# A change to a kernel

A Trainium2 kernel in raw Bass for eight cores. Each change is traced through the code before it is run; then its result is given, and at the end why.

## The inputs

From the reference program:

~~~python
D_MODEL = 4096
BATCH = 4
SEQ = 2048
DEPTH = 1
DEC_BATCH = 128
DEC_SEQ = 4
PAST_LEN = 16384
PAGE_SIZE = 128
N_MEM = 256
D_POOL = 3 * D_MODEL // 8
D_CONV = 3 * D_MODEL // 8
D_XATTN = D_MODEL - D_POOL - D_CONV
N_XHEADS = 4
XHEAD_DIM = D_XATTN // N_XHEADS
POOL_WINDOWS = (2, 4, 8, 16)
N_POOL_GROUPS = len(POOL_WINDOWS)
POOL_GROUP = D_POOL // N_POOL_GROUPS
POOL_STATE = max(POOL_WINDOWS) - 1
CONV_WIDTH = 31
CONV_STATE = CONV_WIDTH - 1
D_IN = 2 * D_POOL + 3 * D_CONV + 2 * D_XATTN
EPS = 1e-6
kernel_name = "pool_conv_memory_hybrid_step"
def setup_inputs(seed: int = 0) -> dict:
    key = jax.random.key(seed)
    ks = jax.random.split(key, 24)
    f32 = jnp.float32
    nrm = lambda k, shape, scale: jax.random.normal(k, shape, f32) * scale
    return {
        "x_prompt": nrm(ks[0], (BATCH, SEQ, D_MODEL), 1.0),
        "mem_prompt": nrm(ks[1], (BATCH, N_MEM, D_MODEL), 1.0),
        "x_sample": nrm(ks[2], (DEC_BATCH, DEC_SEQ, D_MODEL), 1.0),
        "cache_mem_k": nrm(ks[3], (DEPTH, DEC_BATCH, N_MEM, N_XHEADS, XHEAD_DIM), 1.0),
        "cache_mem_v": nrm(ks[4], (DEPTH, DEC_BATCH, N_MEM, N_XHEADS, XHEAD_DIM), 1.0),
        "state_pool": nrm(ks[5], (DEPTH, DEC_BATCH, POOL_STATE, D_POOL), 1.0),
        "state_conv": nrm(ks[6], (DEPTH, DEC_BATCH, CONV_STATE, D_CONV), 0.5),
        "norm_g": 1.0 + nrm(ks[7], (DEPTH, D_MODEL), 0.02),
        "mem_norm_g": 1.0 + nrm(ks[8], (DEPTH, D_MODEL), 0.02),
        "w_in": nrm(ks[9], (DEPTH, D_MODEL, D_IN), D_MODEL ** -0.5),
        "w_mem_k": nrm(ks[10], (DEPTH, D_MODEL, D_XATTN), D_MODEL ** -0.5),
        "w_mem_v": nrm(ks[11], (DEPTH, D_MODEL, D_XATTN), D_MODEL ** -0.5),
        "w_pool": nrm(ks[12], (DEPTH, N_POOL_GROUPS, POOL_GROUP, POOL_GROUP), POOL_GROUP ** -0.5),
        "pool_scale": 1.0 + nrm(ks[13], (DEPTH, D_POOL), 0.02),
        "w_dw": nrm(ks[14], (DEPTH, CONV_WIDTH, D_CONV), CONV_WIDTH ** -0.5),
        "b_dw": nrm(ks[15], (DEPTH, D_CONV), 0.01),
        "conv_ln_g": 1.0 + nrm(ks[16], (DEPTH, D_CONV), 0.02),
        "conv_ln_b": nrm(ks[17], (DEPTH, D_CONV), 0.01),
        "w_pw": nrm(ks[18], (DEPTH, D_CONV, D_CONV), D_CONV ** -0.5),
        "w_out": nrm(ks[19], (DEPTH, D_MODEL, D_MODEL), D_MODEL ** -0.5),
        "final_norm_g": 1.0 + nrm(ks[20], (D_MODEL,), 0.02),
    }
~~~

## The kernel

This version passes the check below. Parts that the changes do not touch are left out, as marked.

~~~python
import contextlib
import collections
import numpy as np
import concourse.bass as bass
import concourse.mybir as mybir
from concourse.bass_utils import run_bass_kernel_spmd
F32 = mybir.dt.float32
BF16 = mybir.dt.bfloat16
AF = mybir.ActivationFunctionType
ALU = mybir.AluOpType
AX = mybir.AxisListType
NCORES = 8
D = 4096
NPR = 1024
NH = 32
NS = 64
NT = NPR + NH + NS
W = NPR + NS
EPS = 1e-6
POOLW = (2, 4, 8, 16)
C_G, C_MG, C_PSC, C_BDW, C_LNG, C_LNB, C_WDW, C_INV, C_END = 0, 32, 64, 76, 88, 100, 112, 484, 548
# ... lines 22 to 38 left out
    ("u", 9, (8,), 291), ("gg", 10, (), 294), ("vv", 10, (), 304), ("u", 10, (), 309), ("u", 11, (), 313), ("ga", 9, (), 316),
    ("ga", 10, (9,), 325), ("gg", 11, (10,), 334), ("vv", 11, (), 343), ("ga", 11, (), 348), ("mix", 11, (), 348),
    ("q", 0, (), 356), ("q", 1, (), 366), ("q", 2, (), 376), ("q", 3, (), 384), ("q", 4, (), 384), ("st", 0, (), 384),
    ("q", 5, (), 384), ("q", 6, (), 384), ("q", 7, (), 384),
)
SCORES = [("s", j // 3) if j % 3 == 1 else ("p", j - (j + 1) // 3) for j in range(12)]
# ... lines 45 to 51 stand in the diff
FINISH = {PLACE[7, t] + (1 if t < 7 else 0): t for t in range(8)}
FINISH[PLACE[7, 9]] = 8
FT = (0, 1, 2, 3, 4, 5, 6)
WO_AT = (10, 11, 12, 0, 1, 2, 3, 4, 5, 6, 7, 8, 9, 10, 0, 1, 2, 3, 4, 5, 6, 8, 9, 10, 7, 0, 1, 2, 3, 4, 5, 6)
WO_ORDER = tuple(range(20)) + (20, 21, 24, 22, 23, 25, 26, 27, 28, 29, 30, 31)
# ... lines 57 to 60 left out
        self.sem, self.known, self.by = sem, known, by
        self.n, self.found = 0, {}
    def up(self, *name):
        assert not name or name not in self.found or self.by > 1, name
        self.n += self.by
        self.found[name] = self.n
        return self.by
    def at(self, *name):
        return self.by if self.known is None else self.known[name]
def build_program(known=None):
    nc = bass.Bass("TRN2", target_bir_lowering=False)
    def din(name, shape):
        return nc.dram_tensor(name, list(shape), F32, kind="ExternalInput").ap()
    def dout(name, shape):
        return nc.dram_tensor(name, list(shape), F32, kind="ExternalOutput").ap()
# ... lines 76 to 91 left out
    y_d = dout("y", [W, D])
# ... lines 93 to 98 left out
    with contextlib.ExitStack() as st:
        ntile = [0]
        def at(name, off, shape, dt):
            ntile[0] += 1
            size = int(np.prod(shape)) * (4 if dt is F32 else 2)
            assert off % 32 == 0 and BASE + off + size <= TOP, (name, off, size, TOP - BASE)
            return nc.alloc_sbuf_tensor_at("%s_%d" % (name, ntile[0]), [128] + list(shape), dt, offset=BASE + off)
        HT = at("HT", 0, [32, NT], BF16)
        HTS = 32 * NT * 2
# ... lines 108 to 110 left out
        IDB = at("IDB", o + 2208, [128], BF16)
        NST = at("NST", o + 2720, [36], F32)
        R = o + 2880
        R_SS = R + 26112
# ... lines 115 to 117 left out
        R_EA = R + 99200
# ... lines 119 to 126 left out
        EU = at("EU", R_AT, [EUW], F32)
        TW = [at("TW", R_AT + 5440 * (1 + i), [EUW], F32) for i in range(2)]
        SGt = at("SGt", R_AT + 10880, [W], F32)
        PL = [at("PL", R_AT + 16320 + 2176 * i, [W], BF16) for i in range(3)]
        WP = at("WP", R_AT + 22848, [3, 384], BF16)
# ... lines 132 to 136 left out
        HM = at("HM", R_YB + 21760, [32, 256], BF16)
        KST = [at("KST", R_END, [256], F32), at("KST", R_YB + 38144, [256], F32)]
        XT = [at("XT", R, [D], F32), at("XT", R + 16384, [D], F32), at("XT", R_AT + 512, [D], F32)]
        XN = [at("XN", R_YB + 4352, [D], BF16), at("XN", R_YB + 13056, [D], BF16)]
# ... lines 141 to 143 left out
        QC = at("QC", R + 78336, [1, W], BF16)
        Q = [QA[:, c, :] for c in range(5)] + [QB[:, 0, :], QB[:, 1, :], QC[:, 0, :]]
        MU = at("MU", R_EA, [W], F32)
        RS = at("RS", R_EA + 4352, [W], F32)
        ONF = at("ONF", R_END, [128], F32)
        LNX = [at("LNX", R_SS + 2176 * LN_ORDER.index(j), [W], BF16) for j in range(12)]
        CCB = [at("CCB", R + 52224 + 2176 * j, [W], BF16) for j in range(12)]
        c_off = [R + 80512] + [R_Q + 2176 * c for c in range(5)] + [R_HI, R_LO]
        CCC = [at("CCC", c_off[c], [W], BF16) for c in range(8)]
        SGB = at("SGB", R + 82688, [W], F32)
        KT = at("KT", R_EA, [8, 256], BF16)
        PB = at("PB", R_EA + 4096, [4, 256], BF16)
# ... lines 156 to 158 left out
        VB = at("VB", R_SS, [2, 1024], BF16)
        SGC = [at("SGC", R_SS + 4096 + 4352 * i, [W], F32) for i in range(2)]
        w_off = [8192 * i for i in range(8)] + [R_SS + 8192 * i for i in range(3)] + [HTS, HTS + 8192]
        WO = [at("wo", off, [8, 512], BF16) for off in w_off]
        XY = [at("XY", off, [512], F32) for off in [R_EA + 2048 * i for i in range(4)] + [R + 82688, R + 84736, 65536, 67584]]
        JK = at("JK", 65536 + 4096, [512], BF16)
        SSQ = at("SSQ", 65536 + 5120, [9, 8], F32)
        SP2 = at("SP2", 65536 + 5568, [8], F32)
        R2 = at("R2", 65536 + 5440, [32], F32)
        MH = at("MH", R + 112256, [128], F32)
        YF = [at("YF", R_SS + 4096 * i, [1024], F32) for i in range(6)]
        FG = at("FG", HTS, [D], F32)
        YC = [at("YC", HTS + 16384 + 4096 * i, [1024], F32) for i in range(2)]
        YQ = [at("YQ", off, [512], F32) for off in (R + 78336, R - 2880)]
        CC = CCA + CCB + CCC
        PZ = [st.enter_context(nc.psum_tensor("pz%d" % i, [128, 1024], F32)) for i in range(3)]
        PS = [st.enter_context(nc.psum_tensor("ps%d" % i, [128, 512], F32)) for i in range(2)]
        PZ16 = [t.bitcast(BF16) for t in PZ]
        PS16 = [t.bitcast(BF16) for t in PS]
        PO = [PZ[i // 2][:, (i % 2) * 512:(i % 2) * 512 + 512] for i in range(6)] + [PS[i][:, :] for i in range(2)]
        TB = [(PZ16[b // 2][:, (b % 2) * 1024:(b % 2) * 1024 + 1024] if b < 6 else PS16[b - 6][:, 0:1024])
              .rearrange("p (k n) -> p k n", k=8) for b in range(8)]
        counts = {}
        def count(name, by):
            counts[name] = Count(st.enter_context(nc.semaphore(name)), None if known is None else known[name], by)
            return counts[name]
        pe, act, dve = count("pe_done", 1), count("act_done", 1), count("dve_done", 1)
        consts_in, ident_in = [count("consts_in%d" % i, 16) for i in range(2)], count("ident_in", 16)
        x_in = [count("x_in%d" % i, 16) for i in range(3)]
        w_loaded = [count("w_in%d" % i, 16) for i in range(NSLOT)]
        wp_in, kt_in, vb_in, fg_in = (count(n, 16) for n in ("wp_in", "kt_in", "vb_in", "fg_in"))
        esa_in, eus_in = count("esa_in", 16), count("eus_in", 16)
        css_out, pss_out, psp_out = count("css_out", 16), count("pss_out", 16), count("psp_out", 16)
        csp_out = [count("csp_out%d" % i, 16) for i in range(2)]
        kst_out = [count("kst_out%d" % i, 16) for i in range(2)]
        y_parked = [count("y_parked%d" % i, 16) for i in range(3)]
        y_back = [count("y_back%d" % i, 16) for i in range(3)]
        wo_in = [count("wo_in%d" % i, 16) for i in range(13)]
        xr_in = [count("xr_in%d" % i, 16) for i in range(8)]
# ... lines 198 to 204 stand in the diff
        last_z, last_s = [None] * 3, [None] * 2
        jobs = []
        def hold(job, z=None, s=None):
            jobs.append(job)
            if z is not None:
# ... lines 210 to 250 left out
        after = {}
        def note(what):
            after.setdefault(len(LOADS) - 1 + NSLOT, []).append(what)
        for kind, i, mixes, _ in MAIN:
            if kind == "k":
                LOADS += [("mk", 2 * i + h) for h in range(2)]
            elif kind == "v":
                LOADS += [("mv", 4 * i + h) for h in range(4)]
            elif kind in FIRST:
# ... lines 260 to 276 left out
        holder = dict(enumerate(po_before))
        queue = collections.deque(sorted(range(8), key=lambda i: jobs.index(po_before[i])))
        bank, bank_before = [], []
        for n, bt in enumerate(ORDER):
            bank.append(queue.popleft())
            bank_before.append(holder[bank[n]])
            holder[bank[n]] = n
            if bt not in HELD:
                queue.append(bank[n])
        def home(n):
            b, t = ORDER[n]
            if (b, t) in HELD:
                return PO[bank[n]]
            if (b, t) not in KEPT:
                return XY[n % 8][:]
            return YC[b // 2][:, 512 * (b % 2):512 * (b % 2) + 512] if b < 4 else YQ[b - 4][:]
        def col(c):
            return CS[:, c:c + 1]
        TILES = [(x_d[128 * i:min(NT, 128 * i + 128), :], min(NT - 128 * i, 128)) for i in range(9)]
        TILES += [(mem_d[0:128, :], 128), (mem_d[128:256, :], 128)]
        SEGS = ((0, 512), (512, 1024), (1024, W))
# ... lines 298 to 303 stand in the diff
                n = LOAD[what]
                tensor.wait_ge(w_loaded[n % NSLOT].sem, w_loaded[n % NSLOT].at(n))
                return slots[n % NSLOT][0:128, 0:k * (2048 // k if k != 12 else 128)].rearrange("p (k n) -> p k n", k=k)
            def z_free(job):
                b = z_before[job]
# ... lines 309 to 316 left out
            def transposes(i, half, banks):
                rows = TILES[i][1]
# ... lines 319 to 323 left out
                for q, b in zip(qs, banks):
                    if 0 < i < 9:
                        tensor.wait_ge(dve.sem, dve.at("ht", i - 1, q))
                    elif i >= 9 and half == 1:
                        tensor.wait_ge(dve.sem, dve.at("ht", i, q + 2))
                    for k in range(8):
                        kc = q * 8 + k
                        ins = tensor.transpose(out=TB[b][:, k, 0:rows], in_=XN[i % 2][0:rows, kc * 128:(kc + 1) * 128],
                                               identity=IDB[0:rows, 0:rows])
                    ins.then_inc(pe.sem, pe.up("tr", i, q))
            def piece(kind, u, p, half):
                view = slot_view(("in", 2 * FIRST[kind] + half), 16)
                tensor.wait_ge(dve.sem, dve.at("ht", 2 * p + 1, 1))
                for k in range(16):
                    kc = half * 16 + k
                    ins = tensor.matmul(PZ[u][:, p * 256:p * 256 + 256], lhsT=view[:, k, :], rhs=HT[:, kc, p * 256:p * 256 + 256],
                                        start=kc == 0, stop=kc == 31)
                return ins
            def unit(kind, i, middle=None):
# ... lines 343 to 345 left out
                for half in range(2):
                    what = ("in", 2 * (FIRST[kind] + i) + half)
                    view = slot_view(what, 16)
                    for k in range(16):
# ... lines 350 to 356 left out
                        for sg, c in todo:
                            if sg < 2:
                                ins = tensor.matmul(PZ[z][:, sg * 512:sg * 512 + 512], lhsT=view[:, c % 16, :],
                                                    rhs=HT[:, c, sg * 512:sg * 512 + 512], start=c == 0, stop=c == 31)
                            else:
                                ins = tensor.matmul(PS[s][:, 0:NT - lo], lhsT=view[:, c % 16, :], rhs=HT[:, c, lo:NT],
                                                    start=c == 0, stop=c == 31)
                    ins.then_inc(pe.sem, pe.up("used", LOAD[what]))
            def mix(j):
# ... lines 366 to 371 left out
                for cc in range(3):
                    for sg, (a, b) in enumerate(SEGS):
                        out = PZ[z][:, a:b] if sg < 2 else PS[s][:, 0:NS]
                        ins = tensor.matmul(out, lhsT=WP[:, cc, dj * 128:(dj + 1) * 128], rhs=PL[cc][:, a:b], start=cc == 0, stop=cc == 2)
                ins.then_inc(pe.sem, pe.up("mix", j))
            def k_unit(c):
                z = zs["k", c]
                z_free(("k", c))
                for half in range(2):
                    view = slot_view(("mk", 2 * c + half), 16)
                    for k in range(16):
                        kc = half * 16 + k
                        ins = tensor.matmul(PZ[z][:, 0:256], lhsT=view[:, k, :], rhs=HM[:, kc, :], start=kc == 0, stop=kc == 31)
                    ins.then_inc(pe.sem, pe.up("used", LOAD["mk", 2 * c + half]))
            def v_unit(v):
                z = zs["v", v]
                z_free(("v", v))
                for q in range(4):
                    view = slot_view(("mv", 4 * v + q), 8)
                    for k in range(8):
                        kc = q * 8 + k
                        for m in range(2):
                            ins = tensor.matmul(PZ[z][:, m * 512:m * 512 + 256], lhsT=HM[:, kc, m * 128:(m + 1) * 128],
                                                rhs=view[:, k, :], start=kc == 0, stop=kc == 31)
                    ins.then_inc(pe.sem, pe.up("used", LOAD["mv", 4 * v + q]))
            def stats():
                tensor.wait_ge(dve.sem, dve.at("ones"))
                for n, src in enumerate((SS, QS)):
# ... lines 400 to 402 left out
                    for sg, (a, b) in enumerate(SEGS):
                        out = PZ[z][:, a:b] if sg < 2 else PS[s][:, 0:NS]
                        ins = tensor.matmul(out, lhsT=ONF[:], rhs=src[:, a:b], start=True, stop=True)
                    ins.then_inc(pe.sem, pe.up("st", n))
            def probs_transposed(j):
# ... lines 408 to 411 left out
                for h in range(4):
                    for mc in range(2):
                        ins = tensor.transpose(out=tv[:, 2 * h + mc, :], in_=PB[:, h, mc * 128:(mc + 1) * 128], identity=IDB[:])
                ins.then_inc(pe.sem, pe.up("tr2", j))
            def scores(j):
# ... lines 417 to 420 left out
                if kind == "p":
# ... lines 422 to 424 left out
                    for h in range(4):
                        for ec in range(2):
                            c = 2 * h + ec
                            ins = tensor.matmul(PZ[z][:, h * 256:(h + 1) * 256], lhsT=Q[c][:, i * 128:(i + 1) * 128], rhs=KT[:, c, :],
# ... lines 429 to 432 left out
                for h in range(4):
                    for ec in range(2):
                        c = 2 * h + ec
                        for jj in range(4):
                            s_ = 4 * i + jj
                            w0 = NPR + (4 * s_ if s_ < 8 else 4 * s_ - 28)
                            ins = tensor.matmul(PZ[z][32 * jj:32 * jj + 32, h * 256:(h + 1) * 256], lhsT=Q[c][:, w0:w0 + 32],
# ... lines 440 to 444 left out
            def pv_sample(q, h):
# ... lines 446 to 449 left out
                for jj in range(2 * h, 2 * h + 2):
                    s_ = 4 * q + jj
                    view = slot_view(("cv", s_), 2)
                    for c in range(8):
                        for mc in range(2):
                            o_ = c * 16 + 4 * jj - 8 * h
                            ins = tensor.matmul(PZ[z][:, o_:o_ + 4], lhsT=view[:, mc, c * 128:(c + 1) * 128],
                                                rhs=PTS[:, 2 * (c // 2) + mc, 4 * s_:4 * s_ + 4], start=mc == 0, stop=mc == 1)
                    ins.then_inc(pe.sem, pe.up("used", LOAD["cv", s_]))
            def pv_prompt(c):
# ... lines 460 to 462 left out
                for mc in range(2):
                    for sg in range(2):
                        ins = tensor.matmul(PZ[z][:, sg * 512:(sg + 1) * 512], lhsT=VB[:, mc, c * 128:(c + 1) * 128],
# ... lines 466 to 477 left out
            for u, kind in enumerate(("gg", "vv")):
                for half in range(2):
                    what = ("in", 2 * FIRST[kind] + half)
                    view = slot_view(what, 16)
                    for k in range(16):
                        kc = half * 16 + k
                        ins = tensor.matmul(PS[u][:, 0:NT - NPR], lhsT=view[:, k, :], rhs=HT[:, kc, NPR:NT], start=kc == 0, stop=kc == 31)
# ... lines 485 to 513 left out
            for j in range(12):
# ... lines 515 to 523 left out
                for kc in range(12):
                    for sg, (a, b) in enumerate(SEGS):
                        out = PZ[z][:, a:b] if sg < 2 else PS[s][:, 0:NS]
                        ins = tensor.matmul(out, lhsT=view[:, kc, :], rhs=LNX[kc][:, a:b], start=kc == 0, stop=kc == 11)
                ins.then_inc(pe.sem, pe.up("used", LOAD["pw", j]))
# ... lines 529 to 542 left out
            def quarters(n, b, t, qs):
                to = OT[t][0]
                for q in qs:
# ... lines 546 to 549 left out
                    for k in range(8):
                        kc = 8 * q + k
                        ins = tensor.matmul(PO[bank[n]], lhsT=CC[kc][:, to:to + 128], rhs=WO[WO_AT[k_]][:, k, :],
                                            start=kc == 0, stop=kc == 31)
                    if t == 7 and b < 6 and b % 2:
                        ins.then_inc(pe.sem, pe.up("wo", k_))
                    elif q == 3:
                        ins.then_inc(pe.sem, pe.up("y", n))
                if t == 7 and b < 6 and b % 2:
                    pe.found["y", n] = pe.n
            def bank_free(n):
                before = bank_before[n]
                if isinstance(before, int):
                    tensor.wait_ge(dve.sem, dve.at("yt", before))
# ... lines 564 to 566 left out
            for n, (b, t) in enumerate(ORDER):
                if n != 1:
                    bank_free(n)
                if t == 9:
                    for q in range(4):
# ... lines 572 to 574 left out
                        for k in range(8):
                            kc = 8 * q + k
                            for h in range(2):
                                ins = tensor.matmul(PO[bank[n]][64 * h:64 * h + 64, :], lhsT=CC[kc][:, NPR:W],
                                                    rhs=WO[WO_AT[4 * (b - 1 + h) + q]][:, k, :], start=kc == 0, stop=kc == 31)
                        ins.then_inc(pe.sem, pe.up("wo", 4 * (b - 1) + q))
                    pe.found["y", n] = pe.n
                elif n == 0:
                    quarters(0, 0, 0, (0, 1, 2))
                    bank_free(1)
                    quarters(1, 0, 1, (0, 1, 2))
                    quarters(0, 0, 0, (3,))
                elif n == 1:
# ... lines 588 to 595 stand in the diff
                rows, xt, xn = TILES[i][1], XT[i % 3], XN[i % 2]
                scalar.wait_ge(x_in[i % 3].sem, x_in[i % 3].at(i))
                if i >= 2:
                    scalar.wait_ge(pe.sem, pe.at("tr", i - 2, 1))
                scalar.activation(out=xn[0:rows, :], in_=xt[0:rows, :], func=AF.Square,
                                  accum_out=NST[0:rows, i:i + 1]).then_inc(act.sem, act.up("xsq", i))
                scalar.wait_ge(act.sem, act.n)
                scalar.activation(out=NST[0:rows, 12 + i:13 + i], in_=NST[0:rows, i:i + 1], func=AF.Sqrt, scale=1.0 / D,
                                  bias=EPS).then_inc(act.sem, act.up("rms", i))
                scalar.wait_ge(dve.sem, dve.at("rstd", i))
                scalar.activation(out=xn[0:rows, 0:2048], in_=xt[0:rows, 0:2048], func=AF.Copy,
                                  scale=NST[0:rows, 24 + i:25 + i]).then_inc(act.sem, act.up("xn", i))
# ... lines 608 to 637 left out
            def take_ga(j):
# ... lines 639 to 641 left out
                scalar.activation(out=SGt[:, NPR:W], in_=PS[s][:, 0:NS], func=AF.Silu).then_inc(act.sem, act.up("s", ("ga", j)))
# ... lines 643 to 680 left out
            def take_probs(j):
# ... lines 682 to 693 left out
                for k in range(8):
                    ins = scalar.copy(out=dv[:, k], in_=sv[:, k])
# ... lines 696 to 709 left out
            for kind, i, _, steps in MAIN:
# ... lines 711 to 725 left out
                elif kind == "q":
                    if i == 5:
                        scalar.wait_ge(dve.sem, dve.at("var"))
                        scalar.activation(out=RS[:], in_=RS[:], func=AF.Sqrt, scale=1.0, bias=EPS).then_inc(act.sem, act.up("std"))
# ... lines 730 to 738 left out
            for j in range(12):
# ... lines 740 to 743 left out
                scalar.activation(out=SGB[:, NPR:W], in_=PS[s][:, 0:NS], func=AF.Silu).then_inc(act.sem, act.up("s", ("gb", j)))
# ... lines 745 to 750 left out
            for c in range(8):
# ... lines 752 to 755 left out
                scalar.activation(out=SGC[b][:, NPR:W], in_=PS[s][:, 0:NS], func=AF.Silu).then_inc(act.sem, act.up("s", ("gc", c)))
# ... lines 757 to 760 left out
            def finish(n):
# ... lines 762 to 764 left out
                if t < 8:
                    scalar.wait_ge(dve.sem, dve.at("sum", t))
                    squares = R2[:, t:t + 1]
                else:
                    scalar.wait_ge(pe.sem, pe.at("halves"))
                    squares = PO[queue[0]][:, 0:1]
                scalar.activation(out=R2[:, 10 + t:11 + t], in_=squares, func=AF.Sqrt, scale=1.0 / D, bias=EPS).then_inc(
                    act.sem, act.up("rms2", t))
                rs = R2[:, 20 + t:21 + t]
                if t == 7:
                    scalar.wait_ge(dve.sem, dve.at("rstd2", t))
                    for i, (y, c0) in enumerate(((YQ[0][:], 2048), (YQ[1][:], 2560), (home(PLACE[6, 7]), 3072))):
                        scalar.activation(out=y, in_=y, func=AF.Copy, scale=rs).then_inc(act.sem, act.up())
                        scalar.wait_ge(act.sem, act.n)
                        scalar.dma_start(out=y_d[896:1024, c0:c0 + 512], in_=y).then_inc(last_out[i].sem, last_out[i].up(0))
# ... lines 780 to 793 stand in the diff
                if n:
                    scalar.wait_ge(act.sem, act.at("ysq", n - 1))
                if t == 9:
                    c = b // 2
                    scalar.activation(out=JK[:], in_=yt, func=AF.Square, accum_out=SP2[:, c:c + 1]).then_inc(act.sem, act.up("ysq", n))
                    finish(n)
                    continue
                scalar.activation(out=JK[:], in_=yt, func=AF.Square, accum_out=SSQ[:, t, b:b + 1]).then_inc(act.sem, act.up("ysq", n))
                finish(n)
        def vector_program():
            vector = nc.vector
            def take_transposed(i, half, banks):
                rows = TILES[i][1]
                dst, gcol, c0 = (HT, C_G, 128 * i) if i < 9 else (HM, C_MG, (i - 9) * 128)
                for q, b in zip(TH[half][0], banks):
                    vector.wait_ge(pe.sem, pe.at("tr", i, q))
                    vector.tensor_tensor(
                        out=dst[:, q * 8:(q + 1) * 8, c0:c0 + rows], in0=TB[b][:, :, 0:rows],
                        in1=CS[:, gcol + q * 8:gcol + q * 8 + 8][:, :, None].broadcast_to([128, 8, rows]), op=ALU.mult).then_inc(
                        dve.sem, dve.up("ht", i, q))
            def norm(i):
                rows = TILES[i][1]
                vector.wait_ge(act.sem, act.at("rms", i))
                vector.reciprocal(out=NST[0:rows, 24 + i:25 + i], in_=NST[0:rows, 12 + i:13 + i]).then_inc(dve.sem, dve.up("rstd", i))
                vector.wait_ge(dve.sem, dve.n)
                vector.tensor_scalar(out=XN[i % 2][0:rows, 2048:4096], in0=XT[i % 3][0:rows, 2048:4096], scalar1=NST[0:rows, 24 + i:25 + i],
                                     scalar2=None, op0=ALU.mult).then_inc(dve.sem, dve.up("xn", i))
            def unit_done(kind, i):
                vector.wait_ge(pe.sem, pe.at("used", LOAD["in", 2 * (FIRST[kind] + i) + 1]))
            def take_vv(j):
# ... lines 824 to 826 left out
                vector.tensor_tensor(out=EA[b][:, 0:NH], in0=PS[s][:, 0:NH], in1=EA[b][:, 0:NH], op=ALU.mult).then_inc(dve.sem, dve.up())
                vector.wait_ge(esa_in.sem, esa_in.at(j))
                vector.tensor_tensor(out=ESA[:, :, 30:34], in0=PS[s][:, NH:NH + NS].rearrange("p (s r) -> p s r", s=16),
                                     in1=SGS[b][:].rearrange("p (s r) -> p s r", s=16), op=ALU.mult).then_inc(dve.sem, dve.up("s", ("vv", j)))
                vector.tensor_tensor(out=EA[b][:, NH:], in0=PZ[z][:, :], in1=EA[b][:, NH:], op=ALU.mult).then_inc(
# ... lines 832 to 834 left out
                ys = YB[j][:, NPR:W].rearrange("p (s r) -> p s r", s=16)
# ... lines 836 to 840 left out
                for t_ in range(4):
                    vector.wait_ge(dve.sem, dve.at("s", ("vv", j)) if t_ == 0 else dve.n)
                    vector.tensor_tensor(out=tmp, in0=ESA[:, :, t_:t_ + 31], in1=CS[:, wc:wc + 31][:, None, :].broadcast_to([128, 16, 31]),
                                         op=ALU.mult).then_inc(dve.sem, dve.up("esa", j) if t_ == 3 else dve.up())
                    vector.wait_ge(dve.sem, dve.n)
                    vector.tensor_reduce(out=ys[:, :, t_:t_ + 1], in_=tmp, axis=AX.X, op=ALU.add).then_inc(dve.sem, dve.up())
                vector.wait_ge(dve.sem, dve.n)
                vector.tensor_scalar(out=ys, in0=ys, scalar1=col(C_BDW + j), scalar2=None, op0=ALU.add).then_inc(dve.sem, dve.up("ys", j))
            def conv(j, k):
                b = j % 2
                wc = C_WDW + j * 31
                if k < TAPS:
                    for h in range(2):
                        o_ = YB[j][:, h * 512:(h + 1) * 512]
                        i_ = EA[b][:, 2 + k + h * 512:2 + k + h * 512 + 512]
                        if k == 0:
                            vector.wait_ge(dve.sem, dve.at("z", ("vv", j)))
                            vector.tensor_scalar(out=o_, in0=i_, scalar1=col(wc), scalar2=col(C_BDW + j), op0=ALU.mult, op1=ALU.add).then_inc(
# ... lines 859 to 877 left out
            def take_u(j):
# ... lines 879 to 884 left out
                src = EU
                for l in range(1, g + 2):
# ... lines 887 to 892 left out
                    src = TW[l % 2]
# ... lines 894 to 975 left out
            for kind, i, mixes, steps in MAIN:
# ... lines 977 to 987 left out
                elif kind == "u":
                    take_u(i)
                elif kind == "mix":
                    take_mix(i)
                elif kind == "st":
# ... lines 993 to 995 left out
                elif kind == "q" and i == 5:
# ... lines 997 to 1001 left out
                elif kind == "q" and i == 6:
                    for j in LN_ORDER[2:]:
                        layer_norm(j)
            for j in range(12):
# ... lines 1006 to 1008 left out
                vector.tensor_tensor(out=CCB[j][:, NPR:W], in0=PS[s][:, 0:NS], in1=SGB[:, NPR:W], op=ALU.mult).then_inc(
                    dve.sem, dve.up("s", ("pw", j)))
                vector.tensor_tensor(out=CCB[j][:, 0:NPR], in0=PZ[z][:, :], in1=SGB[:, 0:NPR], op=ALU.mult).then_inc(
# ... lines 1012 to 1014 left out
            for c in range(8):
# ... lines 1016 to 1019 left out
                vector.tensor_tensor(out=CCC[c][:, NPR:W], in0=OS[:, c, :], in1=SGC[b][:, NPR:W], op=ALU.mult).then_inc(dve.sem, dve.up())
                vector.wait_ge(pe.sem, pe.at("pv", c))
                vector.tensor_tensor(out=CCC[c][:, 0:NPR], in0=PZ[z][:, :], in1=SGC[b][:, 0:NPR], op=ALU.mult).then_inc(
                    dve.sem, dve.up("z", ("pv", c)))
            def root(t):
                vector.wait_ge(act.sem, act.at("rms2", t))
# ... lines 1026 to 1059 stand in the diff
                vector.wait_ge(pe.sem, pe.at("y", n))
                vector.wait_ge(xr_in[n % 8].sem, xr_in[n % 8].at(n))
                vector.tensor_tensor(out=home(n), in0=PO[bank[n]], in1=XY[n % 8][:], op=ALU.add).then_inc(dve.sem, dve.up("yt", n))
                if (b, t) == (6, 0):
                    vector.wait_ge(fg_in.sem, fg_in.at(0))
# ... lines 1065 to 1071 stand in the diff
                            vector.tensor_tensor(out=y, in0=y, in1=FG[64 * h:64 * h + 64, c0:c0 + 512], op=ALU.mult).then_inc(
# ... lines 1073 to 1079 stand in the diff
                if n in FINISH:
                    if FINISH[n] == 8:
                        finish_samples()
                    else:
                        finish_tile(FINISH[n])
        def gpsimd_program():
# ... lines 1086 to 1099 left out
            for k in range(4, len(LOADS)):
# ... lines 1101 to 1103 left out
                for what, i in after.get(k, ()):
# ... lines 1105 to 1107 left out
                    elif what == "kt":
# ... lines 1109 to 1112 left out
                    elif what == "vb":
# ... lines 1114 to 1117 left out
            for k in WO_ORDER:
                if k in (1, 2):
                    gpsimd.wait_ge(pe.sem, pe.at("used", LOAD["in", 2 * (FIRST["gc"] + 4 + k) + 1]))
                elif k in (3, 7):
                    gpsimd.wait_ge(pe.sem, pe.at("used", LOAD["in", 2 * (FIRST["gc"] + 7) + (k == 7)]))
                elif k == 11:
                    gpsimd.wait_ge(dve.sem, dve.at("z", ("pv", 7)))
                elif k > 12:
# ... lines 1126 to 1135 stand in the diff
                    gpsimd.wait_ge(yt_out[n % 8].sem, yt_out[n % 8].at(n))
                gpsimd.dma_start(out=YF[m % 6][:], in_=y_d[128 * t:128 * t + 128, p * 1024:(p + 1) * 1024]).then_inc(
                    yf_in[m % 6].sem, yf_in[m % 6].up(m))
        def sync_program():
            sync = nc.sync
            def x_load(i):
                src, rows = TILES[i]
# ... lines 1143 to 1145 left out
                sync.dma_start(out=XT[i % 3][0:rows, :], in_=src).then_inc(x_in[i % 3].sem, x_in[i % 3].up(i))
# ... lines 1147 to 1174 left out
            def xr_load(n):
                if n >= len(ORDER):
                    return
                b, t = ORDER[n]
                xr, sem = XY[n % 8], xr_in[n % 8]
                if n >= 8:
                    sync.wait_ge(act.sem, act.at("ysq", n - 8))
                    if ORDER[n - 8] not in KEPT + HELD:
# ... lines 1183 to 1189 left out
            def yf_store(m):
                t, p = FT[m // 3], m % 3
                sync.wait_ge(dve.sem, dve.at("yf", m))
                sync.dma_start(out=y_d[128 * t:128 * t + 128, p * 1024:(p + 1) * 1024], in_=YF[m % 6][:]).then_inc(
                    yf_out[m % 6].sem, yf_out[m % 6].up(m))
            def yt_store(n, c0):
                t = ORDER[n][1]
                sync.dma_start(out=y_d[128 * t:128 * t + 128, c0:c0 + 512], in_=XY[n % 8][:]).then_inc(yt_out[n % 8].sem, yt_out[n % 8].up(n))
# ... lines 1198 to 1211 left out
            for kind, i, _, steps in MAIN:
                for j, k in conv_steps(done, steps):
                    if k == TAPS and j < 3:
                        sync.wait_ge(dve.sem, dve.at("conv", j, TAPS - 1))
                        sync.dma_start(out=y_d[128 * j:128 * j + 128, 0:W], in_=YB[j][:]).then_inc(y_parked[j].sem, y_parked[j].up(j))
# ... lines 1217 to 1219 left out
                elif kind == "u":
                    stores_u(i)
                elif kind == "k":
                    sync.wait_ge(act.sem, act.at("z", ("k", i)))
                    sync.dma_start(out=mk_d[i], in_=KST[i % 2][:]).then_inc(kst_out[i % 2].sem, kst_out[i % 2].up(i))
                elif kind == "v":
# ... lines 1226 to 1229 left out
                elif kind == "mix":
                    sync.wait_ge(dve.sem, dve.at("z", ("mix", 11)))
                    for j in range(3):
                        sync.wait_ge(y_parked[j].sem, y_parked[j].at(j))
                        sync.dma_start(out=YF3[j][:], in_=y_d[128 * j:128 * j + 128, 0:W]).then_inc(y_back[j].sem, y_back[j].up(j))
# ... lines 1235 to 1238 left out
            for n, (b, t) in enumerate(ORDER):
                if n == PLACE[1, 0]:
                    sync.wait_ge(pe.sem, pe.at("wo", 2))
                    sync.dma_start(out=FG[:], in_=fg_d).then_inc(fg_in.sem, fg_in.up(0))
                xr_load(n + 3)
                if b < 6 and t < 7:
                    sync.wait_ge(dve.sem, dve.at("yt", n))
                    yt_store(n, 512 * b)
                if n not in FINISH:
# ... lines 1248 to 1273 stand in the diff
        gpsimd_program()
        sync_program()
        for c in counts.values():
            for engine in (nc.tensor, nc.scalar, nc.vector, nc.gpsimd, nc.sync):
                engine.wait_ge(c.sem, c.n)
    return nc, {name: c.found for name, c in counts.items()}
def _host_inputs(inp):
# ... lines 1281 to 1290 left out
    def tiled(w, kk, n):
        k, c = w.shape
# ... lines 1293 to 1332 left out
def kernel(**inputs):
# ... lines 1334 to 1339 left out
    R = res.results
# ... lines 1341 to 1363 left out
~~~

## The check

Each version is built for the chip and then run in the instruction-level simulator with its race detector on. The run must end, and the outputs must be finite and agree with the reference within bounds. A version can fail by a data race, a semaphore race, a deadlock, NaN or inf, wrong values, a read of memory that it has not written, or a refusal by the build. The simulator fills memory that was never written with NaN and refuses most reads of bytes that still belong to an earlier tile. The race detector takes semaphore waits and drains, with what follows from them, as order. Queue order serves between TensorE's matmuls and transposes, except in the row-tile case below; on another engine it does not order a compute instruction's write after an earlier compute instruction's read, whatever the distance. It also counts as data races, when nothing orders them, two engines on one PSUM bank and 32-partition quadrant, reads included; two matmuls from different row tiles of one tiling mode into one bank and quadrant; and two Pool instructions in which different Q7 cores both read or both write the same 16 partitions, the cores being counted from each operand's start partition. A wait on an engine's compute instruction covers its earlier compute instructions. Most reads of SBUF or PSUM bytes last written under another tensor's name are refused, padding included.

## Change 1, to the kernel above

~~~diff
--- before.py
+++ after.py
@@ -45,7 +45,7 @@
 ACT_READS = ("gg", "u", "ga", "k", "v", "q", "gb", "gc", "tr", "pvs")
 PIECES = {3: ((0, 0),), 4: ((1, 0),), 5: ((0, 1),), 6: ((1, 1),), 7: ((0, 2), (1, 2)), 8: ((0, 3), (1, 3))}
 ORDER = [(b, t) for b in range(6) for t in (((9,) if b % 2 else ()) + tuple(range(8)))]
-ORDER += [(6, 0), (6, 1), (7, 0), (7, 1), (6, 2), (7, 2)] + [(b, t) for t in range(3, 8) for b in (6, 7)] + [(7, 9)]
+ORDER += [(b, t) for t in range(8) for b in (6, 7)] + [(7, 9)]
 PLACE = {bt: n for n, bt in enumerate(ORDER)}
 KEPT = tuple((b, 7) for b in range(6))
 HELD = ((1, 9), (3, 9), (5, 9))
@@ -198,7 +198,7 @@
         yt_out = [count("yt_out%d" % i, 16) for i in range(8)]
         yf_in = [count("yf_in%d" % i, 16) for i in range(6)]
         yf_out = [count("yf_out%d" % i, 16) for i in range(6)]
-        last_out = [count("last_out%d" % i, 16) for i in range(5)]
+        last_out = [count("last_out%d" % i, 16) for i in range(4)]
         kept_out = count("kept_out", 16)
         zs, ss = {}, {}
         z_before, s_before = {}, {}
@@ -298,6 +298,10 @@
         LO = {"gg": NPR, "vv": NPR, "u": NPR + 16, "ga": NPR + NH, "q": NPR + NH, "gb": NPR + NH, "gc": NPR + NH}
         OT = [(128 * i, 128 * i, 128) for i in range(8)] + [(NPR, NPR + NH, NS)]
         TH = (((2, 3), (4, 5)), ((0, 1), (6, 7)))
+        def pair_store(engine, sem, c, src):
+            for h in range(2):
+                c0 = 1024 * c + 512 * h
+                engine.dma_start(out=y_d[NPR:W, c0:c0 + 512], in_=src[64 * h:64 * h + 64, :]).then_inc(sem.sem, sem.up("pair", c, h))
         def tensor_program():
             tensor = nc.tensor
             def slot_view(what, k):
@@ -588,8 +592,12 @@
                     quarters(1, 0, 1, (3,))
                 else:
                     quarters(n, b, t, (0, 1, 2, 3))
-            tensor.wait_ge(dve.sem, dve.at("sum", 8))
-            tensor.matmul(PO[queue[0]][:, 0:1], lhsT=MH[:], rhs=SP2[:, 4:5], start=True, stop=True).then_inc(pe.sem, pe.up("halves"))
+            tensor.wait_ge(dve.sem, dve.at("mh"))
+            tensor.wait_ge(dve.sem, dve.at("yt", holder[queue[0]]))
+            for c in range(4):
+                tensor.wait_ge(act.sem, act.at("ysq", PLACE[2 * c + 1, 9]))
+                ins = tensor.matmul(PO[queue[0]][:, 0:1], lhsT=MH[:], rhs=SP2[:, c:c + 1], start=c == 0, stop=c == 3)
+            ins.then_inc(pe.sem, pe.up("halves"))
         def scalar_program():
             scalar = nc.scalar
             def norm(i):
@@ -780,14 +788,11 @@
                 elif t == 8:
                     scalar.wait_ge(dve.sem, dve.at("rstd2", t))
                     for i in range(2):
-                        f = YF[3 + i]
                         scalar.wait_ge(yf_out[3 + i].sem, yf_out[3 + i].at(15 + i))
-                        scalar.activation(out=f[:, 0:512], in_=home(PLACE[HELD[i]]), func=AF.Copy, scale=rs).then_inc(act.sem, act.up())
-                        scalar.wait_ge(act.sem, act.n)
-                        for h in range(2):
-                            c0 = 1024 * i + 512 * h
-                            scalar.dma_start(out=y_d[NPR:W, c0:c0 + 512], in_=f[64 * h:64 * h + 64, 0:512]).then_inc(
-                                last_out[3 + i].sem, last_out[3 + i].up(0))
+                        scalar.activation(out=YF[3 + i][:, 0:512], in_=home(PLACE[HELD[i]]), func=AF.Copy, scale=rs).then_inc(
+                            act.sem, act.up("pair", i))
+                    scalar.wait_ge(act.sem, act.at("pair", 1))
+                    pair_store(scalar, last_out[3], 1, YF[4][:, 0:512])
             for n, (b, t) in enumerate(ORDER):
                 yt = home(n)
                 scalar.wait_ge(dve.sem, dve.at("yt", n))
@@ -1026,34 +1031,43 @@
                 vector.reciprocal(out=R2[:, 20 + t:21 + t], in_=R2[:, 10 + t:11 + t]).then_inc(dve.sem, dve.up("rstd2", t))
                 vector.wait_ge(dve.sem, dve.n)
                 return R2[:, 20 + t:21 + t]
-            def scaled(y, rs, c0, a, b, name):
-                vector.scalar_tensor_tensor(out=y[a:b, :], in0=y[a:b, :], scalar=rs[a:b, :], in1=FG[a:b, c0:c0 + y.shape[1]],
+            def scaled(y, rs, c0, name):
+                vector.scalar_tensor_tensor(out=y[:, :], in0=y[:, :], scalar=rs, in1=FG[:, c0:c0 + y.shape[1]],
                                             op0=ALU.mult, op1=ALU.mult).then_inc(dve.sem, dve.up(*name))
             def finish_tile(t):
+                if t == 7:
+                    pieces(6, (0,))
                 vector.wait_ge(act.sem, act.at("ysq", PLACE[7, t]))
                 vector.tensor_reduce(out=R2[:, t:t + 1], in_=SSQ[:, t, :], axis=AX.X, op=ALU.add).then_inc(dve.sem, dve.up("sum", t))
+                if t == 7:
+                    pieces(6, (1,))
                 rs = root(t)
                 if t == 7:
                     for p in range(2):
                         vector.tensor_scalar(out=YC[p][:], in0=YC[p][:], scalar1=rs, scalar2=None, op0=ALU.mult).then_inc(
                             dve.sem, dve.up("yc", p))
                 else:
-                    scaled(home(PLACE[6, t]), rs, 3072, 0, 128, ("y6", t))
-                scaled(home(PLACE[7, t]), rs, 3584, 0, 128, ("y7", t))
-                if t < 7:
-                    pieces(t, rs)
-            def pieces(t, rs):
-                for p in range(3):
+                    scaled(home(PLACE[6, t]), rs, 3072, ("y6", t))
+                scaled(home(PLACE[7, t]), rs, 3584, ("y7", t))
+                if t == 7:
+                    pieces(6, (2,))
+                if t < 6:
+                    pieces(t, (0, 1, 2))
+            def pieces(t, ps):
+                rs = R2[:, 20 + t:21 + t]
+                for p in ps:
                     m = 3 * FT.index(t) + p
                     vector.wait_ge(yf_in[m % 6].sem, yf_in[m % 6].at(m))
-                    scaled(YF[m % 6], rs, 1024 * p, 0, 128, ("yf", m))
+                    scaled(YF[m % 6], rs, 1024 * p, ("yf", m))
             def finish_samples():
-                vector.wait_ge(act.sem, act.at("ysq", PLACE[7, 9]))
-                vector.tensor_reduce(out=SP2[:, 4:5], in_=SP2[:, 0:4], axis=AX.X, op=ALU.add).then_inc(dve.sem, dve.up("sum", 8))
+                y = YF[5][:, 512:1024]
+                vector.wait_ge(yf_out[5].sem, yf_out[5].at(17))
+                for h in range(2):
+                    rows = slice(64 * h, 64 * h + 64)
+                    vector.tensor_tensor(out=y[rows, :], in0=home(PLACE[7, 9])[rows, :], in1=FG[rows, 3072 + 512 * h:3584 + 512 * h],
+                                         op=ALU.mult).then_inc(dve.sem, dve.up())
                 rs = root(8)
-                for h in range(2):
-                    scaled(home(PLACE[7, 9]), rs, 3072 + 512 * h, 64 * h, 64 * h + 64, ("pair", 3, h))
-                vector.wait_ge(yf_out[5].sem, yf_out[5].at(17))
+                vector.tensor_scalar(out=y, in0=y, scalar1=rs, scalar2=None, op0=ALU.mult).then_inc(dve.sem, dve.up("pair", 3))
                 vector.tensor_scalar(out=YF[5][:, 0:512], in0=home(PLACE[5, 9]), scalar1=rs, scalar2=None, op0=ALU.mult).then_inc(
                     dve.sem, dve.up("pair", 2))
             for n, (b, t) in enumerate(ORDER):
@@ -1065,7 +1079,7 @@
                     vector.wait_ge(act.sem, act.at("ysq", PLACE[5, 7]))
                     for y, c0, c1 in ((YC[0], 0, 1024), (YC[1], 1024, 2048), (YQ[0], 2048, 2560), (YQ[1], 2560, 3072)):
                         vector.tensor_tensor(out=y[:], in0=y[:], in1=FG[:, c0:c1], op=ALU.mult).then_inc(dve.sem, dve.up("kept", c0))
-                elif (b, t) == (6, 1):
+                elif (b, t) == (7, 0):
                     for i, bt in enumerate(HELD):
                         for h in range(2):
                             y, c0 = home(PLACE[bt])[64 * h:64 * h + 64, :], 1024 * i + 512 * h
@@ -1073,7 +1087,7 @@
                                 dve.sem, dve.up("held", i, h))
                     for h in range(2):
                         vector.tensor_tensor(out=MH[:, 64 * h:64 * h + 64], in0=IDB[:, 0:64], in1=IDB[:, 64:128], op=ALU.add).then_inc(
-                            dve.sem, dve.up())
+                            dve.sem, dve.up(*(("mh",) if h else ())))
                 elif (b, t) == (6, 7):
                     vector.wait_ge(act.sem, act.at("ysq", n))
                     vector.tensor_tensor(out=home(n), in0=home(n), in1=FG[:, 3072:3584], op=ALU.mult).then_inc(dve.sem, dve.up("y6", 7))
@@ -1126,10 +1140,11 @@
                     gpsimd.wait_ge(pe.sem, pe.at("wo", max(x for x in range(k) if WO_AT[x] == WO_AT[k])))
                 gpsimd.dma_start(out=WO[WO_AT[k]][:].rearrange("p k n -> p (k n)"), in_=w_out_d[k]).then_inc(
                     wo_in[WO_AT[k]].sem, wo_in[WO_AT[k]].up(k))
-            gpsimd.wait_ge(pe.sem, pe.at("wo", 23))
             for m in range(21):
                 t, p = FT[m // 3], m % 3
-                if m >= 6:
+                if m < 6:
+                    gpsimd.wait_ge(pe.sem, pe.at("wo", 21 + m // 2))
+                else:
                     gpsimd.wait_ge(yf_out[m % 6].sem, yf_out[m % 6].at(m - 6))
                 for b in (2 * p, 2 * p + 1):
                     n = PLACE[b, t]
@@ -1248,26 +1263,29 @@
                     continue
                 t = FINISH[n]
                 if t == 8:
-                    for h in range(2):
-                        sync.wait_ge(dve.sem, dve.at("pair", 3, h))
-                        sync.dma_start(out=y_d[NPR:W, 3072 + 512 * h:3584 + 512 * h], in_=XY[n % 8][64 * h:64 * h + 64, :]).then_inc(
-                            kept_out.sem, kept_out.up(2 + h))
+                    sync.wait_ge(dve.sem, dve.at("pair", 3))
+                    pair_store(sync, kept_out, 3, YF[5][:, 512:1024])
+                    sync.wait_ge(act.sem, act.at("pair", 0))
+                    pair_store(sync, kept_out, 0, YF[3][:, 0:512])
                     sync.wait_ge(dve.sem, dve.at("pair", 2))
-                    for h in range(2):
-                        sync.dma_start(out=y_d[NPR:W, 2048 + 512 * h:2560 + 512 * h], in_=YF[5][64 * h:64 * h + 64, 0:512]).then_inc(
-                            kept_out.sem, kept_out.up(4 + h))
+                    pair_store(sync, kept_out, 2, YF[5][:, 0:512])
                     continue
                 if t < 7:
                     sync.wait_ge(dve.sem, dve.at("y6", t))
                     yt_store(PLACE[6, t], 3072)
                 else:
+                    yf_store(18)
+                    yf_store(19)
                     for p in range(2):
                         sync.wait_ge(dve.sem, dve.at("yc", p))
-                        sync.dma_start(out=y_d[896:1024, 1024 * p:1024 * p + 1024], in_=YC[p][:]).then_inc(kept_out.sem, kept_out.up(p))
+                        sync.dma_start(out=y_d[896:1024, 1024 * p:1024 * p + 1024], in_=YC[p][:]).then_inc(kept_out.sem, kept_out.up("yc", p))
                 sync.wait_ge(dve.sem, dve.at("y7", t))
                 yt_store(PLACE[7, t], 3584)
-                for p in range(3 if t < 7 else 0):
-                    yf_store(3 * FT.index(t) + p)
+                if t < 6:
+                    for p in range(3):
+                        yf_store(3 * FT.index(t) + p)
+                elif t == 7:
+                    yf_store(20)
         tensor_program()
         scalar_program()
         vector_program()
~~~

### Trace

1. The hunks, in order.
   - ORDER: the tail becomes (6,t),(7,t) for t = 0..7, then (7,9). PLACE, FINISH, banks and XY slots n % 8 follow.
   - `last_out` shrinks from 5 semaphores to 4.
   - `pair_store` is new: two half-row DMAs on one semaphore.
   - TensorE tail: four accumulating matmuls over `SP2[:, c:c + 1]` into `PO[queue[0]]` replace the one on column 4.
   - ScalarE: YF[3] and YF[4] are filled, and only pair 1 is stored there.
   - VectorE: `pieces` takes a list of parts, tile 6's pieces move into tile 7, `finish_samples` is rewritten into YF[5][:, 512:1024], the held block moves to (7,0), and "mh" is named.
   - Pool: the YF loads wait on "wo" 21 + m // 2.
   - Sync: yf stores 18, 19 and 20 move to t = 7, and pair stores 3, 0 and 2 go out on `kept_out`.

2. Indices. Blocks b = 0..5 give 8+9+8+9+8+9 = 51 entries. So (6,t) = 51+2t, (7,t) = 52+2t and (7,9) = 67. FINISH holds 53+2t for t < 7 (53 to 65), 66 for t = 7 and 67 for 8, with no collision. Does an XY slot come round before its store? Sync at iteration n loads n+3, whose slot belonged to n-5. For n-5 = 51+2t that is iteration 56+2t, and `yt_store(PLACE[6, t], 3072)` was issued at 53+2t. The wait is on something already issued.

3. `last_out`. Scalar uses entries 0..2 at t = 7 and `last_out[3]` in the pair store, so four suffice. Repeated `up` names would be tolerated by `self.by > 1`, since these count by 16.

4. TensorE tail. Which bank is `queue[0]`? Three banks stay with HELD, five rotate, and the oldest at the end is that of n = 63, (6,6). `tensor.wait_ge(dve.sem, dve.at("yt", holder[queue[0]]))` covers its evacuation. SP2 columns are c = b // 2 for b = 1, 3, 5, 7, thus 0..3, each waited for through "ysq" of `PLACE[2 * c + 1, 9]`. MH is waited for by "mh", which sits on the second of its two writes. Flags: start at c = 0, stop at c = 3. Scalar waits "halves" only after issuing "ysq" 67, so there is no cycle.

5. Pool. YF[i] is at R_SS + 4096 i and WO slots 8, 9, 10 are at R_SS + 8192 i. YF 0 and 1 therefore lie on slot 8, 2 and 3 on slot 9, 4 and 5 on slot 10. The last users in WO_AT are k = 21, 22, 23, and m = 0..5 wait on 21, 21, 22, 22, 23, 23. Those increments come at (5,7), the last use of block 5. The narrower waits match the bytes.

6. Pieces and stores. For t = 0, m = 0..2; for t = 5, m = 15..17; tile 6 has m = 18..20 in slots 0..2. Vector at n = 66 does yf 18, sum 7, yf 19, root, yc, y7, yf 20. Sync waits in order on yf 18, yf 19, yc, y7, yf 20, so no wait reverses that. Load 18 needs `yf_out[0].at(12)`, stored at t = 4. The scalar `R2[:, 26:27]` was written in `root(6)` at n = 65, and that function ends in a wait on `dve.n`.

7. Held block at (7,0), n = 52. It writes in place over held sums that ScalarE squared. The (6,0) branch at n = 51 waits "ysq" of `PLACE[5, 7]`, and that ScalarE count also covers the earlier `ysq` of all three held entries. Closed.

8. `finish_samples`, n = 67. The output goes to YF[5][:, 512:1024] after `vector.wait_ge(yf_out[5].sem, yf_out[5].at(17))`, so store 17 has left that slot. Columns are 3072 for partitions 0..63 and 3584 for 64..127, as the (7,9) matmuls place blocks 6 and 7. Operands share a start partition in each half, so the form is legal.

   Who orders the input? `home(67)` is XY[67 % 8] = XY[3]. It is written by the VectorE instruction just before:
   `vector.tensor_tensor(out=home(n), in0=PO[bank[n]], in1=XY[n % 8][:], op=ALU.add).then_inc(dve.sem, dve.up("yt", n))`.
   The new code then reads `in0=home(PLACE[7, 9])[rows, :]` on the same engine.

9. Does any wait lie between them? For (7,9) none of the special branches applies, and `FINISH[n] == 8` leads straight into `finish_samples`. The only wait there is `yf_out[5].at(17)`. Store 17 is issued by sync at n = 63 after "yf" 17, four entries before "yt" 67, so its completion says nothing about that write. The removed line `vector.wait_ge(act.sem, act.at("ysq", PLACE[7, 9]))` did: ScalarE squares after waiting for "yt" 67. Its replacement on TensorE holds back only the "halves" matmul.

10. Does VectorE's queue supply the order? The Trainium skill's VectorE page says the pipeline drain does not make a same-engine read after write safe, and reports a following op seeing the tail of the previous op's output stale. The check counts semaphore waits and drains as order, and does not count queue order between two compute instructions of VectorE. The h = 0 half reads partitions 0..63 of bytes written by the preceding VectorE instruction, with no wait on `dve.sem`. The two accesses are unordered on every schedule.

11. The rest of `finish_samples`. `root(8)` waits "rms2" 8, issues the reciprocal and waits `dve.n`, which covers both new products before `tensor_scalar(out=y, in0=y, ...)`. Pair 2 uses YF[5][:, 0:512], disjoint from y. ScalarE's "ysq" 67 and the new product both only read XY[3].

12. Pair stores. Sync waits "pair" 3, then ScalarE's "pair" 0, then "pair" 2. ScalarE waits "pair" 1 before its own DMAs. YF[3] and YF[4] are rewritten after `yf_out` 15 and 16. The sources are complete and no cycle appears.

13. Weighing. The order, banks, slots, semaphore counts and store sequence close. One place does not: the read of XY[3] in `finish_samples` directly after its VectorE write at n = 67, with the covering wait gone. It is met on every schedule. Stale values are a lesser possibility that the detector should precede. The forecast is a data race on SBUF between those two VectorE instructions.

Verdict before the run: it fails with a data race (chance of passing: 5 in 100).

### Result

The version failed with a data race.

~~~text
RaceCondition: Single-core race (core 0)
READ(XY_130_172) without proper synchronization with prior op WRITE(XY_130_172) which is DVE instruction #1347, but this READ is only synchronized with DVE instructions through #1342.
Prior Instruction I-16528 : DVE TensorTensor out=[dt.float32@XY_130_172_set:[[512, 128], [1, 512]]] in=[dt.float32@pz0_set+512:[[1024, 128], [1, 512]], dt.float32@XY_130_172_set:[[512, 128], [1, 512]]] op=AluOpType.add  update:S[dve_done]++1
Current Instruction I-16530 : DVE TensorTensor out=[dt.float32@YF_145_187_set+512:[[1024, 64], [1, 512]]] in=[dt.float32@XY_130_172_set:[[512, 64], [1, 512]], dt.float32@FG_146_188_set+3072:[[4096, 64], [1, 512]]] op=AluOpType.mult  update:S[dve_done]++1
~~~

## Trying a fix

Steps 8 to 10 found this fault. I-16528, DVE #1347, is the add that writes XY_130_172 for (7,9); I-16530 is the half 0 product, ordered only through #1342. `finish_samples` needs a wait on "yt" of `PLACE[7, 9]` ahead of both halves.

~~~diff
--- before.py
+++ after.py
@@ -1062,4 +1062,5 @@
             def finish_samples():
                 y = YF[5][:, 512:1024]
+                vector.wait_ge(dve.sem, dve.at("yt", PLACE[7, 9]))
                 vector.wait_ge(yf_out[5].sem, yf_out[5].at(17))
                 for h in range(2):
~~~

The wait counts the completion of the add itself, so both products read a finished XY[3]. The increment belongs to the preceding VectorE instruction, which waits on nothing later, so no cycle arises and no count or space changes. The remaining risk is a fault that the first one hid after this point: the pair products, the "halves" matmuls or the last stores. Steps 4, 11 and 12 close there, so a pass is likely. Chance of passing: 89 in 100.

The patched version passed the check.

The run confirms that one wait on "yt" 67 clears the reported race and that the rest of change 1 passes; it was not run on a chip. The patch cures the fault. The products still need not wait for the squaring. The same line would serve just after the `yf_out[5].at(17)` wait.

## Why change 1 failed

The rule comes from the stated check: among compute instructions, queue order serves only between TensorE's matmuls and transposes, and there not between two matmuls from different row tiles of one tiling mode into one bank and quadrant; between other compute instructions whose accesses conflict, a semaphore wait or a drain, or what follows from them, is needed. Before the change, `vector.wait_ge(act.sem, act.at("ysq", PLACE[7, 9]))` covered the write through ScalarE, which itself waits for "yt".

On a chip harm is unclear: the Trainium skill's VectorE page says the drain does not make such a read safe, but its measured cases are a `[P,1]` scalar and a read of a tail, not a whole 512-column tile read from its first column.

The trace in hindsight. The forecast was right, and by the true cause. Steps 8 and 9 decided it, by looking for a wait between the add and the first product and finding one that says nothing of the add; step 10 supplied the rule.

To carry over. When a change deletes a cross-engine wait, list every same-engine access that the wait also ordered. Under this check, a VectorE read of bytes that an earlier VectorE instruction wrote needs a drain or a wait that covers that write, on `dve.sem` or on a count that another engine gives after it has itself waited for the write. The same holds on every engine but TensorE.
